# A change to a kernel

A Trainium2 kernel in raw Bass. Each change is traced through the code before it is run; then its result is given, and at the end why.

## The inputs

From the reference program:

~~~python
D_MODEL = 1024
BATCH = 1
SEQ = 512
DEPTH = 2
N_EVEN = (DEPTH + 1) // 2
N_ODD = DEPTH // 2
EPS = 1e-6
ROPE_THETA = 10000.0
NEG_INF = -1e30
TINY = 1e-30
FORCE_SCORE = 1e9
Q_BLOCK = 128
S5_WIDTH = D_MODEL // 2
S5_GROUP = 16
S5_GROUPS = S5_WIDTH // S5_GROUP
S5_STATE = 64
DT_MIN = 1e-3
DT_MAX = 1e-1
MLA_HEADS = 4
MLA_NOPE = 128
MLA_ROPE = 64
MLA_V = 128
MLA_WIDTH = MLA_HEADS * MLA_V
MLA_KV_RANK = D_MODEL // 4
MLA_Q_RANK = 3 * MLA_KV_RANK
EVEN_SPLITS = (S5_WIDTH, S5_WIDTH, MLA_Q_RANK, MLA_KV_RANK, MLA_ROPE, MLA_WIDTH)
EVEN_IN = sum(EVEN_SPLITS)
EVEN_MIX = S5_WIDTH + MLA_WIDTH
NSA_HEADS = 8
NSA_GROUPS = 2
NSA_REP = NSA_HEADS // NSA_GROUPS
NSA_DIM = 128
NSA_WIDTH = NSA_HEADS * NSA_DIM
NSA_KV = NSA_GROUPS * NSA_DIM
CMP_LEN = 32
CMP_STRIDE = 16
CMP_HIDDEN = 256
SEL_BLOCK = 64
SEL_TOP = 16
SEL_Q_CHUNK = 32
WINDOW = 512
ODD_SPLITS = (NSA_WIDTH, NSA_KV, NSA_KV, NSA_KV, NSA_KV, NSA_KV, NSA_KV, 3 * NSA_HEADS, NSA_WIDTH)
~~~

The reference program's inputs, by name, type and shape:

~~~text
x: float32 [1, 512, 1024]
c: float32 [1, 1024]
positions: int32 [1, 512]
pre_norm_g: float32 [2, 1024]
post_norm_g: float32 [2, 1024]
w_ada: float32 [2, 1024, 3072]
b_ada: float32 [2, 3072]
ev_w_in: float32 [1, 1024, 2624]
ev_lam_re: float32 [1, 32, 64]
ev_lam_im: float32 [1, 32, 64]
ev_log_dt: float32 [1, 32]
ev_b_re: float32 [1, 32, 64, 16]
ev_b_im: float32 [1, 32, 64, 16]
ev_c_re: float32 [1, 32, 16, 64]
ev_c_im: float32 [1, 32, 16, 64]
ev_d_skip: float32 [1, 32, 16]
ev_w_glu: float32 [1, 512, 512]
ev_b_glu: float32 [1, 512]
ev_q_norm_g: float32 [1, 768]
ev_kv_norm_g: float32 [1, 256]
ev_w_uq: float32 [1, 768, 768]
ev_w_ukv: float32 [1, 256, 1024]
ev_w_out: float32 [1, 1024, 1024]
od_w_in: float32 [1, 1024, 3608]
od_cmp_k_pe: float32 [1, 32, 128]
od_cmp_k_w1: float32 [1, 4096, 256]
od_cmp_k_w2: float32 [1, 256, 128]
od_cmp_v_pe: float32 [1, 32, 128]
od_cmp_v_w1: float32 [1, 4096, 256]
od_cmp_v_w2: float32 [1, 256, 128]
od_w_out: float32 [1, 1024, 1024]
~~~

## The kernel

This version passes the check below. Parts that the changes do not touch are left out, as marked.

~~~python
import concourse.bass as bass
from concourse import mybir
from contextlib import ExitStack
import math
import numpy as np
F32 = mybir.dt.float32
F32R = mybir.dt.float32r
I32 = mybir.dt.int32
ALU = mybir.AluOpType
ACT = mybir.ActivationFunctionType
AX = mybir.AxisListType
P = 128
S = 512
# ... lines 14 to 28 left out
HN, GN, REP, DN = 8, 2, 4, 128
# ... lines 30 to 58 left out
def build_trunk(nc, t):
    with ExitStack() as ctx:
# ... lines 61 to 167 left out
        zT = at(14336, HN, S)
# ... lines 169 to 178 left out
        rt1, th1 = at(23152, 2, S), at(24176, 2, S)
# ... lines 180 to 232 left out
        colchunks("wout1", t["od_w_out"][0], 0, 1024)
# ... lines 234 to 241 left out
        SPLIT = [key for key, _, _ in loads if key[0] in ("wout0", "kc", "vc", "ks", "vs", "kw", "vw", "q", "w1", "z", "wout1")]
# ... lines 243 to 249 left out
        def split_high(act, a, key):
            n = sorder[key]
            w_ready(act, key)
            if n >= 2:
                name, count = last_use(SPLIT[n - 2])
                act.wait_ge(sem[name], count)
            for ks in (slice(0, KD // 2), slice(KD // 2, KD)):
                a.copy(hi(key)[:, ks, :], slot(key)[:, ks, :]).then_inc(sem["w_hi"], 1)
        def split_low(dve, v, key):
            for e, ks in enumerate((slice(0, KD // 2), slice(KD // 2, KD))):
                dve.wait_ge(sem["w_hi"], 2 * sorder[key] + e + 1)
                v.tensor_tensor(lo(key)[:, ks, :], slot(key)[:, ks, :], hi(key)[:, ks, :].bitcast(F32), ALU.subtract).then_inc(sem["w_lo"], 1)
        def next_split(n):
            if n == 0 or PJ1[n] == ("gate",) or PJ1[n][-1] % 2:
                return None
            key = weights1(PJ1[n])
            if PJ1[n - 1] != ("gate",) and weights1(PJ1[n - 1]) == key:
                return None
            return SPLIT[sorder[key] + 1]
# ... lines 269 to 299 left out
        def last_use(key):
# ... lines 301 to 313 left out
            if kind in ("wout0", "wout1"):
# ... lines 315 to 330 left out
                for where, src in pieces:
                    sp.dma_start(slot(key)[:, :, where], src).then_inc(sem[f"w_loaded{n % RING}"], 16)
                if n == RING - 1:
                    sp.dma_start(xr[:], xin).then_inc(sem["x_loaded"], 16)
                if key == ("wout0", 3):
                    sp.wait_ge(sem["cqT_done"], 8)
                    sp.dma_start(xr[:], xin).then_inc(sem["x_loaded"], 16)
            for i in range(NT):
                sp.wait_ge(sem["out_res"], 2 * (NT + i + 1))
                sp.dma_start(out[i], xr[:, i, :]).then_inc(sem["stored"], 16)
            sp.wait_ge(sem["stored"], 16 * NT)
        @block.gpsimd
        def _(pool):
            g = nc.gpsimd
            chain = [0]
            def link(ins):
                chain[0] += 1
                ins.then_inc(sem["pool_chain"], 1)
                pool.wait_ge(sem["pool_chain"], chain[0])
            link(g.memset(ident[:], 0.0))
            g.affine_select(out=ident[:], in_=ident[:], compare_op=ALU.not_equal, fill=1.0, base=0,
                            pattern=[[-1, P]], channel_multiplier=1).then_inc(sem["ident_ready"], 1)
            link(g.memset(swap[:], 0.0))
            link(g.affine_select(out=swap[:], in_=swap[:], compare_op=ALU.not_equal, fill=-1.0, base=-64,
                                 pattern=[[-1, P]], channel_multiplier=1))
            g.affine_select(out=swap[:], in_=swap[:], compare_op=ALU.not_equal, fill=1.0, base=64,
                            pattern=[[-1, P]], channel_multiplier=1).then_inc(sem["ident_ready"], 1)
            g.memset(ones[:], 1.0).then_inc(sem["masks_ready"], 1)
            g.memset(neghalf[:], -0.5).then_inc(sem["masks_ready"], 1)
            link(g.memset(cmaskb[:], 0.0))
            g.affine_select(out=cmaskb[:], in_=cmaskb[:], compare_op=ALU.is_ge, fill=NEG, base=0,
                            pattern=[[-1, P]], channel_multiplier=1).then_inc(sem["masks_ready"], 1)
            link(g.memset(cmpmask[:], 0.0))
            g.affine_select(out=cmpmask[:], in_=cmpmask[:], compare_op=ALU.is_ge, fill=NEG, base=-(CL - 1),
                            pattern=[[P, NT], [-CS, NCMP]], channel_multiplier=1).then_inc(sem["masks_ready"], 1)
            link(g.memset(valid[:], 1.0))
            g.affine_select(out=valid[:], in_=valid[:], compare_op=ALU.is_ge, fill=0.0, base=-(CL - 1),
                            pattern=[[P, NT]], channel_multiplier=1).then_inc(sem["masks_ready"], 1)
            pool.wait_ge(sem["ident_ready"], 2)
            g.tensor_copy(identb[:], ident[:]).then_inc(sem["masks_ready"], 1)
            pool.wait_ge(sem["masks_ready"], 2)
            def rstd(l):
                for i in range(NT):
                    pool.wait_ge(sem["msq_done"], NT * l + i + 1)
                    g.tensor_tensor(rsx[:, i:i + 1], msx[:, i:i + 1], neghalf[:, 0:1], ALU.pow).then_inc(sem["rstd_ready"], 1)
            def residual(l):
                for i in range(NT):
                    pool.wait_ge(sem["out_msq"], NT * l + i + 1)
                    g.tensor_tensor(rso[:, i:i + 1], mso[:, i:i + 1], neghalf[:, 0:1], ALU.pow).then_inc(sem["out_rstd"], 1)
                    pool.wait_ge(sem["out_gpg"], 2 * (NT * l + i) + 1)
                    if l == 0 and i == 0:
                        pool.wait_ge(sem["x_loaded"], 32)
                    g.tensor_tensor(xr[:, i, 0:512], xr[:, i, 0:512], (otmp, otmp1)[l][:, i % 2, 0:512], ALU.add).then_inc(sem["out_res"], 1)
            rstd(0)
            pool.wait_ge(sem["stT_done"], 4)
            g.memset(TP, 0.0).then_inc(sem["T_zero"], 1)
            pool.wait_ge(sem["cq_msq"], 1)
            g.tensor_tensor(rst_c, msq_c, neghalf[:], ALU.pow).then_inc(sem["cq_rstd"], 1)
            pool.wait_ge(sem["cq_rstd"], 1)
            for i in range(NT):
                g.tensor_scalar(cqt[:, i, 0:QR], cqt[:, i, 0:QR], rst_c[:, i:i + 1], MSCALE, ALU.mult, ALU.mult).then_inc(sem["cq_scaled"], 1)
                g.tensor_scalar(cqt[:, i, QR:D], cqt[:, i, QR:D], rst_c[:, 4 + i:5 + i], None, ALU.mult).then_inc(sem["cq_scaled"], 1)
            def silu2(z, tanh, n, first, f0=0):
                for f in range(f0, f0 + n):
                    pool.wait_ge(sem["th_act"], first + f - f0 + 1)
                    link(g.tensor_scalar(tanh[:, f % 2, :], tanh[:, f % 2, :], 1.0, None, ALU.add))
                    g.tensor_tensor(z[:, f, :], z[:, f, :], tanh[:, f % 2, :], ALU.mult).then_inc(sem["z_pool"], 1)
            silu2(zaT, th, 4, 0)
            silu2(zbT, th, 4, 4)
            residual(0)
            rstd(1)
            silu2(zT, th1, 4, 8)
            g.memset(vc, 0.0).then_inc(sem["pad_ready"], 1)
            pool.wait_ge(sem["hid_done"], 2)
            g.memset(PcT.rearrange("p h n -> p (h n)"), 0.0).then_inc(sem["pad_ready"], 1)
            silu2(zT, th1, 4, 12, 4)
            residual(1)
        @block.scalar
        def _(act):
            a = nc.scalar
            chain = [0]
            def link(ins):
                chain[0] += 1
                ins.then_inc(sem["act_chain"], 1)
                act.wait_ge(sem["act_chain"], chain[0])
            X = lambda n: small[0:32, NPW + n, :]
            act.wait_ge(sem["colT_done"], 1)
            a.activation(sct[:], bank[0][:, 0:KD], ACT.Tanh, scale=0.5).then_inc(sem["sc_ready"], 1)
            act.wait_ge(sem["lam_loaded"], 48)
            a.activation(dtc, dtc, ACT.Exp).then_inc(sem["lam_exp"], 1)
            act.wait_ge(sem["lam_red"], 1)
            a.activation(X(9), X(2), ACT.Exp).then_inc(sem["lam_exp"], 1)
            a.activation(small[0:32, iX + 2, :], X(2), ACT.Exp, scale=float(L)).then_inc(sem["lam_exp"], 1)
            act.wait_ge(sem["half_ready"], 1)
            act.wait_ge(sem["lam_red"], 2)
            a.activation(X(7), X(5), ACT.Sin).then_inc(sem["lam_sin"], 1)
            a.activation(X(8), X(6), ACT.Sin, scale=-1.0, bias=halfpi[0:32, :]).then_inc(sem["lam_sin"], 1)
            vec = [(V_PRE, t["pre_norm_g"].rearrange("l (k p) -> (l k) p", p=P)),
                   (V_BADA, t["b_ada"].rearrange("l (k p) -> (l k) p", p=P)),
                   (V_POST, t["post_norm_g"].rearrange("l (k p) -> (l k) p", p=P)),
                   (V_QN, t["ev_q_norm_g"].rearrange("l (k p) -> (l k) p", p=P)),
                   (V_KVN, t["ev_kv_norm_g"].rearrange("l (k p) -> (l k) p", p=P)),
                   (V_BGLU, t["ev_b_glu"].rearrange("l (k p) -> (l k) p", p=P)),
                   (V_DSK, t["ev_d_skip"][0].rearrange("(k a) h -> k (a h)", k=4))]
            for r, src in vec:
                act.dma_start(rows[r:r + src.shape[0], :], src).then_inc(sem["vec_loaded"], 16)
            for b in range(2):
                act.dma_start(perows[CL * b:CL * b + CL, :], t[("od_cmp_k_pe", "od_cmp_v_pe")[b]][0]).then_inc(sem["vec_loaded"], 16)
            act.dma_start(cst[:], t["cst"]).then_inc(sem["const_loaded"], 16)
            act.dma_start(posi, t["positions"].to_broadcast([P, S])).then_inc(sem["pos_loaded"], 16)
            act.dma_start(BA[0:64], t["ev_b_re"][0].rearrange("g p h -> p g h")).then_inc(sem["s5_loaded"], 16)
            act.dma_start(BA[64:128], t["ev_b_im"][0].rearrange("g p h -> p g h")).then_inc(sem["s5_loaded"], 16)
            act.dma_start(CN[:, :, 0:64], t["ev_c_re"][0].rearrange("(f a) h p -> (a h) f p", f=4)).then_inc(sem["s5_loaded"], 16)
            act.dma_start(CN[:, :, 64:128], t["ev_c_im"][0].rearrange("(f a) h p -> (a h) f p", f=4)).then_inc(sem["s5_loaded"], 16)
            for e in range(2):
                act.dma_start(wkpe[:, :, 64 * e:64 * e + 64], cols(ev_in, 0, KD, EV_KPE, EV_KPE + RO)).then_inc(sem["small_w_loaded"], 16)
            act.dma_start(wgate[:], cols(od_in, 0, KD, OD_GATE, OD_GATE + 3 * HN)).then_inc(sem["small_w_loaded"], 16)
            for b in range(2):
                act.dma_start(w2[:, b], cols(t[("od_cmp_k_w2", "od_cmp_v_w2")[b]][0], 0, 2, 0, DN)).then_inc(sem["small_w_loaded"], 16)
            def squares(l):
                for i in range(NT):
                    if l == 0 and i == 0:
                        act.wait_ge(sem["x_loaded"], 16)
                    if l == 1:
                        act.wait_ge(sem["out_res"], 2 * (i + 1))
                        act.wait_ge(sem["out_sq"], 2 * NT)
                        if i:
                            act.wait_ge(sem["ssq_done"], NT + i)
                    a.activation((hT[:, 2 * i:2 * i + 2, :] if l == 0 else sqj).rearrange("p k n -> p (k n)"), xr[:, i, :], ACT.Square, accum_out=ssx[:, i:i + 1]).then_inc(sem["ssq_done"], 1)
            def sines(n, sin_out, cos_out, sgn, r_ap, abs_ap):
                act.wait_ge(sem["tab_abs"], n + 1)
                a.activation(sin_out, r_ap, ACT.Sin, scale=sgn).then_inc(sem["tab_sin"], 1)
                a.activation(cos_out, abs_ap, ACT.Sin, scale=-1.0, bias=halfpi[:]).then_inc(sem["tab_cos"], 1)
            squares(0)
            def mod_rows(d0, d1):
                for d in range(d0, d1):
                    act.wait_ge(sem["mod_done"], 2 * d + 2)
                    if d >= 2:
                        act.wait_ge(sem["mcol_done"], d - 1)
                    a.copy(mrow[0:1, d % 2, :], bank[7 * (d % 2)][0:1, :]).then_inc(sem["mrow_act"], 1)
            mod_rows(0, R0)
            act.wait_ge(sem["const_loaded"], 16)
            sines(0, tabM[:, 1, :], tabM[:, 0, :], cst[:, 3:4], ra, rk)
            for b in range(4):
                n = min(16, NPW - 16 * b)
                act.wait_ge(sem["stT_done"], b + 1)
# ... lines 477 to 592 left out
            def mix_high(l, f, mix):
                if l == 0 and f < 4:
                    act.wait_ge(sem["ya_ready"], f + 1)
                else:
                    act.wait_ge(sem["o_dve"], f - 3 if l == 0 else MH + f + 1)
                a.copy(hTr[:, f, :], mix[:, f, :]).then_inc(sem["mix_hi"], 1)
            def attend(l, units, n0, Pb, PTb, nP, mix):
                N, per = len(units), len(units) // (MH, HN)[l]
                for n in range(N + 6):
                    if l == 0 and 2 <= n < 6:
                        mix_high(0, n - 2, mix)
                    if n >= 6 and (n - 5) % per == 0:
                        mix_high(l, (n - 5) // per - 1 + (4, 0)[l], mix)
                    if n < N:
                        h, i, b = units[n]
                        w = P * (i + 1)
                        act.wait_ge(sem["s_max"], n0 + n + 1)
                        if n >= nP:
                            act.wait_ge(sem["pt_done"], n0 + n - nP + 1)
                        a.activation(Pb[:, n % nP, 0:w], bank[SB[n % 3]][:, 0:w], ACT.Exp, bias=smax[:, n % 4:n % 4 + 1],
                                     accum_out=ssum[:, n % 4:n % 4 + 1]).then_inc(sem["s_exp"], 1)
                    m = n - 2
                    if 0 <= m < N and m % 2 == 0:
                        w = P * (units[m][1] + 1)
                        act.wait_ge(sem["pt_done"], n0 + m + 1)
                        if m >= 2:
                            act.wait_ge(sem["pv_done"], n0 + m - 1)
                        a.copy(PTb[:, m % 2, 0:w], bank[TB[m % 2]][:, 0:w]).then_inc(sem["pt_act"], 1)
            act.wait_ge(sem["rope_done"], 3)
            split_high(act, a, SPLIT[0])
            attend(0, U0, 0, Pm, PT, 3, mixT)
            for n in range(1, 5):
                split_high(act, a, SPLIT[n])
            def y_squares(l):
                for e in range(2):
                    for i in range(NT):
                        if e == 0:
                            act.wait_ge(sem["out_half"], l + 1)
                        else:
                            act.wait_ge(sem["out_done"], NT * l + i + 1)
                        n = NT * e + i
                        if n:
                            act.wait_ge(sem["out_sq"], 2 * NT * l + n)
                        a.activation(sqj[:, 0, :], bank[2 * i + e][:, :], ACT.Square, accum_out=sso[:, n:n + 1]).then_inc(sem["out_sq"], 1)
            y_squares(0)
            squares(1)
            for j in range(2):
                act.wait_ge(sem["gpg_done"], 3 + j)
                a.copy(gpg[:, 512 * j:512 * j + 512], bank[6 + j][:, :]).then_inc(sem["gpg_ready"], 1)
            act.wait_ge(sem["xn_ready"], 2 * NT)
            act.dma_start(th1[:, 0, :].bitcast(I32), t["positions"].to_broadcast([P, S])).then_inc(sem["pos_loaded"], 16)
            split_high(act, a, SPLIT[5])
            a.copy(wgate_hi[:], wgate[:]).then_inc(sem["gate_w"], 1)
            hT_tiles(1)
            sines(1, tabN[:, 1, :], tabN[:, 0, :], cst[:, 2:3], rt1[:, 0, :], rt1[:, 1, :])
            n0 = NJ0
            def hidden():
                for b in range(2):
                    src = bank[4 + b][0:NB, 0:CH].rearrange("p (e n) -> p e n", e=2)
                    for key in [("w1", b, j) for j in range(1, 4)] + [("w1", 1, 0) if b == 0 else ("z", 0)]:
                        split_high(act, a, key)
                    act.wait_ge(sem["hid_done"], b + 1)
                    a.copy(hid[b][0:NB], src).then_inc(sem["hid_sq"], 1)
                    a.activation(hsq[b][0:NB], src, ACT.Square).then_inc(sem["hid_sq"], 1)
                for b in range(2):
                    act.wait_ge(sem["hid_arg"], b + 1)
                    a.activation(hsq[b][0:NB], hsq[b][0:NB], ACT.Tanh, scale=C_GELU).then_inc(sem["hid_tanh"], 1)
            for n, tile in enumerate(PJ1):
# ... lines 661 to 681 stand in the diff
                        a.activation(pc, pc, ACT.Exp).then_inc(sem["cs_exp"], 1)
                if kind in ("v", "gate", "z"):
                    pj_wait(n0 + n)
                if kind == "v":
                    a.copy((vs, vw)[tile[1]][:, tile[2], :], b[:, 0:256]).then_inc(sem["v_act"], 1)
                elif kind == "gate":
                    a.activation(gT[0:3 * HN], b[0:3 * HN, :], ACT.Tanh, scale=0.5).then_inc(sem["gate_act"], 1)
                elif kind == "z":
                    z_tile(n0 + n, b, zT, th1, tile[1], 8 + tile[1])
            split_high(act, a, ("wout1", 1))
            act.wait_ge(sem["pad_ready"], 2)
            for h in range(HN):
                act.wait_ge(sem["cpt_done"], h + 1)
                a.copy(PcT[0:NCMP, h, :], bank[h % 2][0:NCMP, :]).then_inc(sem["cpt_act"], 1)
            attend(1, U1, N0, Pm1, PT1, 3, mix1)
            for j in range(2, 4):
                split_high(act, a, ("wout1", j))
            y_squares(1)
        @block.vector
        def _(dve):
            v = nc.vector
            chain = [0]
            def link(ins):
                chain[0] += 1
                ins.then_inc(sem["dve_chain"], 1)
                dve.wait_ge(sem["dve_chain"], chain[0])
            X = lambda n: small[0:32, NPW + n, :]
            v.memset(halfpi[:], math.pi / 2).then_inc(sem["half_ready"], 1)
            v.memset(small[0:32, iP, :], 1.0).then_inc(sem["dve_chain"], 1)
            for r in (iP + TAPS, iF + L, iC + L):
                v.memset(small[0:32, r, :], 0.0).then_inc(sem["dve_chain"], 1)
            for r in (iF, iC):
                v.memset(small[0:32, r, :], 1.0).then_inc(sem["dve_chain"], 1)
            chain[0] += 6
            def reduce_angle(k, r, ang, absr):
                link(v.tensor_scalar(k, ang, 1.0 / TWO_PI, MAGIC, ALU.mult, ALU.add))
                link(v.tensor_scalar(k, k, MAGIC, None, ALU.subtract))
                link(v.scalar_tensor_tensor(r, k, -PI_A, ang, ALU.mult, ALU.add))
                link(v.scalar_tensor_tensor(r, k, -PI_B, r, ALU.mult, ALU.add))
                link(v.scalar_tensor_tensor(r, k, -PI_C, r, ALU.mult, ALU.add))
                link(v.tensor_scalar(r, r, PI_SAFE, -PI_SAFE, ALU.min, ALU.max))
                return v.scalar_tensor_tensor(absr, r, -1.0, r, ALU.mult, ALU.max)
            dve.wait_ge(sem["sc_ready"], 1)
            link(v.scalar_tensor_tensor(sc[:], sct[:], 1.0, bank[0][:, 0:KD], ALU.add, ALU.mult))
            v.tensor_scalar(sc[:], sc[:], 0.5, None, ALU.mult).then_inc(sem["sc_ready"], 1)
            dve.wait_ge(sem["lam_exp"], 1)
            v.tensor_scalar(X(2), X(0), dtc, None, ALU.mult).then_inc(sem["lam_red"], 1)
            link(v.tensor_scalar(X(3), X(1), dtc, None, ALU.mult))
            reduce_angle(X(4), X(5), X(3), X(6)).then_inc(sem["lam_red"], 1)
            def mean_squares(l):
                for i in range(NT):
                    dve.wait_ge(sem["ssq_done"], NT * l + i + 1)
                    v.tensor_scalar(msx[:, i:i + 1], ssx[:, i:i + 1], 1.0 / D, EPS, ALU.mult, ALU.add).then_inc(sem["msq_done"], 1)
            def normalise(l, dst):
                for i in range(NT):
                    dve.wait_ge(sem["rstd_ready"], NT * l + i + 1)
                    v.tensor_scalar(dst[:, i, :], xr[:, i, :], rsx[:, i:i + 1], None, ALU.mult).then_inc(sem["xn_ready"], 1)
            tt = [at(oD + 2048 + 256 * q, 4, NP_) for q in range(4)]
            def cmul(o_re, o_im, a_re, a_im, b_re, b_im, n, last=False):
                T0, T1, T2, T3 = (q[0:32, 0:n, :] for q in tt)
                v.tensor_tensor(T0, a_re, b_re, ALU.mult).then_inc(sem["dve_chain"], 1)
                v.tensor_tensor(T1, a_im, b_im, ALU.mult).then_inc(sem["dve_chain"], 1)
                v.tensor_tensor(T2, a_re, b_im, ALU.mult).then_inc(sem["dve_chain"], 1)
                chain[0] += 3
                link(v.tensor_tensor(T3, a_im, b_re, ALU.mult))
                v.tensor_tensor(o_re, T0, T1, ALU.subtract).then_inc(sem["dve_chain"], 1)
                chain[0] += 1
# ... lines 749 to 1012 left out
            split_low(dve, v, SPLIT[0])
            attend(0, U0, 0, Pm, PT, 3, MH, mixT, zbT, False)
            mix_low(0, 7, mixT)
            for n in range(1, 5):
                split_low(dve, v, SPLIT[n])
# ... lines 1018 to 1020 left out
                    link(v.tensor_tensor(mso[:, i:i + 1], sso[:, i:i + 1], sso[:, NT + i:NT + i + 1], ALU.add))
                    v.tensor_scalar(mso[:, i:i + 1], mso[:, i:i + 1], 1.0 / D, EPS, ALU.mult, ALU.add).then_inc(sem["out_msq"], 1)
                    dve.wait_ge(sem["gpg_ready"], 2 * (l + 1))
                    dve.wait_ge(sem["out_rstd"], NT * l + i + 1)
                    if i >= 2:
                        dve.wait_ge(sem["out_res"], 2 * (NT * l + i - 1))
                    v.scalar_tensor_tensor(tmp[:, i % 2, 0:512], bank[2 * i][:, :], rso[:, i:i + 1], gpg[:, 0:512], ALU.mult, ALU.mult).then_inc(sem["out_gpg"], 1)
                    v.scalar_tensor_tensor(tmp[:, i % 2, 512:], bank[2 * i + 1][:, :], rso[:, i:i + 1], gpg[:, 512:], ALU.mult, ALU.mult).then_inc(sem["out_gpg"], 1)
                    dve.wait_ge(sem["out_gpg"], 2 * (NT * l + i + 1))
                    if l == 0 and i == 0:
                        dve.wait_ge(sem["x_loaded"], 32)
                    v.tensor_tensor(xr[:, i, 512:], xr[:, i, 512:], tmp[:, i % 2, 512:], ALU.add).then_inc(sem["out_res"], 1)
            output(0, otmp)
            mean_squares(1)
            normalise(1, xn1)
            split_low(dve, v, SPLIT[5])
            hT_tiles(1)
            dve.wait_ge(sem["gate_w"], 1)
            v.tensor_tensor(wgater[:], wgate[:], wgate_hi[:].bitcast(F32), ALU.subtract).then_inc(sem["gate_w"], 1)
            dve.wait_ge(sem["pos_loaded"], 32)
            ang = th1[:, 0, :]
            link(v.tensor_copy(rt1[:, 1, :], ang.bitcast(I32)))
            link(v.tensor_scalar(ang, rt1[:, 1, :], cst[:, 0:1], None, ALU.mult))
            reduce_angle(rt1[:, 1, :], rt1[:, 0, :], ang, rt1[:, 1, :]).then_inc(sem["tab_abs"], 1)
            dve.wait_ge(sem["tab_cos"], 2)
            link(v.tensor_scalar(tabN[:, 2:4, :].rearrange("p a n -> p (a n)"), tabN[:, 0:2, :].rearrange("p a n -> p (a n)"), NSCALE, None, ALU.mult))
            n0 = len(PJ0)
            rt = (rt1[:, 0, :], rt1[:, 1, :])
            for n, tile in enumerate(PJ1):
                kind, b = tile[0], bank[n % 4]
                if kind != "z" and next_split(n):
                    split_low(dve, v, next_split(n))
                if tile[0] == "q" and tile[1] in (1, 2):
                    b2 = tile[1] - 1
                    dve.wait_ge(sem["R_hi"], b2 + 1)
                    v.tensor_tensor(Rr[:, b2, :], R[b2].rearrange("p l g n -> p (l g n)"), R_high[:, b2, :].bitcast(F32), ALU.subtract).then_inc(sem["R_lo"], 1)
                if kind in ("cmp", "k", "q"):
                    dve.wait_ge(sem["pj_done"], n0 + n + 1)
                if kind == "cmp":
                    kv, gg = tile[1:]
                    for e in range(2):
                        ins = v.tensor_tensor(R[kv][:, CS * e:CS * e + CS, gg, :],
                                              b[:, CS * e:CS * e + CS * NCMP].rearrange("p (n l) -> p l n", l=CS),
                                              peT[:, CL * kv + CS * e:CL * kv + CS * e + CS].unsqueeze(2).to_broadcast([P, CS, NCMP]), ALU.add)
                        ins.then_inc(sem["kc_ready"], 1)
                elif kind == "k":
                    rope((ksT, kwT)[tile[1]][:, tile[2], :], b[:, :], tabN[:, 2, :], tabN[:, 3, :], 64, rt).then_inc(sem["rope1"], 1)
                    dve.wait_ge(sem["rope1"], sum(x[0] in ("k", "q") for x in PJ1[:n + 1]))
                elif kind == "q":
                    rope(qT[:, tile[1], :], b[:, :], tabN[:, 0, :], tabN[:, 1, :], 64, rt).then_inc(sem["rope1"], 1)
                    dve.wait_ge(sem["rope1"], sum(x[0] in ("k", "q") for x in PJ1[:n + 1]))
            for key in SPLIT[sorder[("w1", 0, 1)]:sorder[("z", 0)] + 1]:
                split_low(dve, v, key)
            dve.wait_ge(sem["gT_done"], 1)
            v.tensor_scalar(gates.rearrange("p i n -> p (i n)"), bank[6][:, 0:NT * 3 * HN], 0.5, 0.5, ALU.mult, ALU.add).then_inc(sem["gate_ready"], 1)
            for b in range(2):
                dve.wait_ge(sem["hid_sq"], 2 * (b + 1))
                hv, qv = hid[b][0:NB], hsq[b][0:NB]
                link(v.tensor_scalar(qv, qv, 0.044715, 1.0, ALU.mult, ALU.add))
                v.tensor_tensor(qv, qv, hv, ALU.mult).then_inc(sem["hid_arg"], 1)
            for b in range(2):
                hv, qv = hid[b][0:NB], hsq[b][0:NB]
                dve.wait_ge(sem["hid_tanh"], b + 1)
                v.scalar_tensor_tensor(hv, qv, 1.0, hv, ALU.add, ALU.mult).then_inc(sem["hid_ready"], 1)
            split_low(dve, v, ("z", 1))
            split_low(dve, v, ("z", 2))
            dve.wait_ge(sem["cmp_done"], 1)
            ends = lambda j: tabN[:, j, CL - 1:CL - 1 + CS * (NCMP - 1) + 1:CS].unsqueeze(1).to_broadcast([P, GN, NCMP])
# ... lines 1089 to 1095 stand in the diff
                ng, sm_, rr = cstat[:, 0, :], cstat[:, 1, :], cstat[:, 2, :]
                dve.wait_ge(sem["cs_done"], b + 1)
                link(v.tensor_tensor(pc4, bank[6 + b][:, 0:496].rearrange("p (r i n) -> p r i n", r=REP, i=NT),
                                     cmpmask[:].unsqueeze(1).to_broadcast([P, REP, NT, NCMP]), ALU.add))
                link(v.reduce_max(ng, Pc[b], AX.X, negate=True))
                v.tensor_tensor(Pc[b], Pc[b], ng.unsqueeze(2).to_broadcast([P, 16, NCMP]), ALU.add).then_inc(sem["cs_sub"], 1)
                dve.wait_ge(sem["cs_exp"], b + 1)
                link(v.reduce_sum(sm_, Pc[b], AX.X))
                link(v.tensor_scalar(sm_, sm_, TINY, None, ALU.max))
                link(v.reciprocal(rr, sm_))
                r4 = rr.rearrange("p (r i) -> p r i", r=REP)
                link(v.tensor_tensor(r4, r4, valid[:].unsqueeze(1).to_broadcast([P, REP, NT]), ALU.mult))
                gt = gates[:, :, 3 * REP * b:3 * REP * (b + 1):3].rearrange("p i r -> p r i")
# ... lines 1109 to 1115 stand in the diff
                split_low(dve, v, ("wout1", j))
            output(1, otmp1)
        @block.tensor
        def _(pe):
            m = nc.tensor
            pe.wait_ge(sem["ident_ready"], 2)
            pe.wait_ge(sem["c_loaded"], 16)
            m.transpose(bank[0][:, 0:KD], rows[0:KD, :], ident[0:KD, 0:KD]).then_inc(sem["colT_done"], 1)
            def mod_row(d):
                if d >= 2:
                    pe.wait_ge(sem["mrow_act"], d - 1)
                for j in (2 * d, 2 * d + 1):
                    key = ("ada", 0, j)
                    w_ready(pe, key)
                    for k in range(KD):
                        ins = m.matmul(bank[7 * (d % 2)][0:1, 256 * (j % 2):256 * (j % 2) + 256], sc[:, k:k + 1], slot(key)[:, k, :],
                                       start=k == 0, stop=k == KD - 1)
                    ins.then_inc(sem["mod_done"], 1)
            def mod_cols(d):
                pe.wait_ge(sem["mrow_act"], d + 1)
                for f in range(4):
                    ins = m.transpose(bank[1][:, 4 * d + f:4 * d + f + 1], mrow[0:1, d % 2, P * f:P * f + P], ident[0:1, 0:1])
                ins.then_inc(sem["mcol_done"], 1)
            pe.wait_ge(sem["sc_ready"], 2)
            mod_row(0)
            for d in range(1, R0):
                mod_row(d)
                mod_cols(d - 1)
                if d == 1:
                    pe.wait_ge(sem["vec_loaded"], 144)
                    m.transpose(bank[6][:, 0:V_N], rows[0:V_N, :], ident[0:V_N, 0:V_N]).then_inc(sem["colT_done"], 1)
                    m.transpose(bank[6][:, 128:192], perows[:, :], ident[0:64, 0:64]).then_inc(sem["colT_done"], 1)
            pe.wait_ge(sem["pw_ready"], 1)
            for j in range(NPW):
                ins = m.transpose(bank[2 + j // 16][0:64, 32 * (j % 16):32 * (j % 16) + 32], small[0:32, j, :], ident[0:32, 0:32])
                if j % 16 == 15 or j == NPW - 1:
                    ins.then_inc(sem["stT_done"], 1)
            pe.wait_ge(sem["s5_loaded"], 64)
            pe.wait_ge(sem["col_ready"], 2)
            for f in range(4):
                ins = m.transpose(bank[6][:, P * f:P * f + P], CN[:, f, :], ident[:])
            ins.then_inc(sem["CT_done"], 1)
            pe.wait_ge(sem["st_act"], 4)
            m.matmul(bank[2][:, :], swap[:], BA.rearrange("p g h -> p (g h)"), start=True, stop=True).then_inc(sem["BB_done"], 1)
            pe.wait_ge(sem["C_act"], 2)
            m.matmul(bank[3][:, :], swap[:], C1.rearrange("p g h -> p (g h)"), start=True, stop=True).then_inc(sem["CT_done"], 1)
            for d in range(R0, 6):
                mod_row(d)
                mod_cols(d - 1)
            mod_cols(5)
            def gate_rows(l):
                pe.wait_ge(sem["mod_ready"], 3 + 3 * l)
                if l == 0:
                    pe.wait_ge(sem["C_act"], 3)
                else:
                    pe.wait_ge(sem["out_gpg"], 2 * NT)
                for k in range(KD):
                    ins = m.matmul(bank[6 + k // 4][:, P * (k % 4):P * (k % 4) + P], gcol[:, l, k:k + 1].to_broadcast([P, P]), ident[:], start=True, stop=True)
                    if k % 4 == 3:
                        ins.then_inc(sem["gpg_done"], 1)
            def x_transposes(l, src):
                for k in range(KD):
                    if l == 0 and k == 0:
                        pe.wait_ge(sem["B_ready"], 1)
                        pe.wait_ge(sem["st_act"], 4)
                    if l == 0 and k == 1:
                        pe.wait_ge(sem["mod_ready"], 1)
                    if l == 1 and k == 0:
# ... lines 1184 to 1393 left out
                                ins.then_inc(sem["out_done"], 1)
                            elif j == 1 and i == NT - 1:
                                ins.then_inc(sem["out_half"], 1)
                    if j in (0, 2):
                        ins.then_inc(sem["wo_used"], 1)
            output(0)
            gate_rows(1)
            x_transposes(1, xn1)
            def pj1_free(n):
                if n < 4:
                    pe.wait_ge(sem[("hT_act", "hT_dve")[n % 2]], 4 + n // 2 + 3)
                    return
                done = PJ1[:n - 3]
                kind = PJ1[n - 4][0]
                count = sum(x[0] == kind for x in done)
                if kind == "cmp":
                    pe.wait_ge(sem["kc_ready"], 2 * count)
                elif kind in ("k", "q"):
                    pe.wait_ge(sem["rope1"], sum(x[0] in ("k", "q") for x in done))
                elif kind == "v":
                    pe.wait_ge(sem["v_act"], count)
                elif kind == "gate":
                    pe.wait_ge(sem["gate_act"], 1)
                else:
                    pe.wait_ge(sem["th_act"], 8 + count)
            def hidden():
                for b in range(2):
                    pe.wait_ge(sem["R_lo"], b + 1)
                    for j in range(4):
                        key = ("w1", b, j)
                        pe.wait_ge(sem["w_lo"], 2 * sorder[key] + 2)
                        for l in range(8):
                            ls = slice(NB * (8 * j + l), NB * (8 * j + l) + NB)
                            ins = three(bank[4 + b][0:NB, 0:CH], R_high[:, b, ls], Rr[:, b, ls],
                                        hi(key)[:, l, :], lo(key)[:, l, :], j + l == 0, j == 3 and l == 7)
                        if j < 3:
                            ins.then_inc(sem["w1_used"], 1)
                    ins.then_inc(sem["hid_done"], 1)
            def compressed():
                pe.wait_ge(sem["small_w_loaded"], 80)
                for b in range(2):
                    pe.wait_ge(sem["hid_ready"], b + 1)
                    for e in range(2):
                        ins = m.transpose(bank[6 + b][:, 64 * e:64 * e + NB], hid[b][0:NB, e, :], ident[0:NB, 0:NB])
                    ins.then_inc(sem["hidT_done"], 1)
                pe.wait_ge(sem["hidT_act"], 2)
                for e in range(2):
                    ins = m.matmul(bank[4][:, 0:NB], w2[:, 0, e, :], hidT[0][:, e, :], start=e == 0, stop=e == 1)
                ins.then_inc(sem["cmp_done"], 1)
                for g in range(GN):
                    for e in range(2):
                        ins = m.matmul(bank[5][0:NCMP, DN * g:DN * g + DN], hidT[1][:, e, NCMP * g:NCMP * g + NCMP], w2[:, 1, e, :],
                                       start=e == 0, stop=e == 1)
                ins.then_inc(sem["cmp_done"], 1)
            def compressed_scores():
                pe.wait_ge(sem["cmp_rope"], 1)
                pe.wait_ge(sem["rope1"], 12)
                for g in range(GN):
                    for r in range(REP):
                        for i in range(NT):
                            c0 = NCMP * (NT * r + i)
                            ins = m.matmul(bank[6 + g][:, c0:c0 + NCMP], qT[:, REP * g + r, P * i:P * i + P], kcT[:, g, :], start=True, stop=True)
                    ins.then_inc(sem["cs_done"], 1)
            for n, tile in enumerate(PJ1):
                if tile == ("z", 0):
                    hidden()
                    pe.wait_ge(sem["gate_act"], 1)
# ... lines 1461 to 1470 stand in the diff
                if kind == "gate":
                    pe.wait_ge(sem["gate_w"], 2)
                else:
                    key = weights1(tile)
                    pe.wait_ge(sem["w_lo"], 2 * sorder[key] + 2)
                for k in range(KD):
                    if n == 0:
                        pe.wait_ge(sem["h_lo"], k + 1)
                    first, last = k == 0, k == KD - 1
                    if kind == "gate":
                        ins = three(b[0:3 * HN, :], wgate_hi[:, k, :], wgater[:, k, :], hTr[:, k, :], hlo1r[:, k, :], first, last)
                    elif kind == "v":
                        ts = slice(P * tile[2], P * tile[2] + P)
                        ins = three(b[:, 0:256], hTr[:, k, ts], hlo1r[:, k, ts], hi(key)[:, k, :], lo(key)[:, k, :], first, last)
                    else:
                        fs = slice(P * (tile[-1] % 2), P * (tile[-1] % 2) + P)
                        ins = three(b[:, :], hi(key)[:, k, fs], lo(key)[:, k, fs], hTr[:, k, :], hlo1r[:, k, :], first, last)
                ins.then_inc(sem["pj_done"], 1)
            pe.wait_ge(sem["th_act"], 16)
            for h in range(HN):
                if h % REP == 0:
                    pe.wait_ge(sem["cs_scaled"], h // REP + 1)
                if h >= 2:
                    pe.wait_ge(sem["cpt_act"], h - 1)
                for i in range(NT):
                    ins = m.transpose(bank[h % 2][0:NCMP, P * i:P * i + P], Pc[h // REP][:, NT * (h % REP) + i, :], ident[:])
                ins.then_inc(sem["cpt_done"], 1)
            def scores1(dst, h, i, b, w):
                m.matmul(dst[:, 0:w], qT[:, h, P * i:P * i + P], (ksT, kwT)[b][:, h // REP, 0:w], start=True, stop=False)
            def extra(dst, h, i):
                m.matmul(dst, vc[:, h // REP, :], PcT[:, h, P * i:P * i + P], start=True, stop=False)
            pe.wait_ge(sem["v_act"], 8)
            pe.wait_ge(sem["cmp_act"], 1)
            pe.wait_ge(sem["cpt_act"], HN)
            attend(U1, N0, scores1, Pm1, PT1, HN, MH, lambda h, b, j: (vs, vw)[b][:, j, DN * (h // REP):DN * (h // REP) + DN], extra)
            output(1)
_INS = ['x', 'c', 'positions', 'pre_norm_g', 'post_norm_g', 'w_ada', 'b_ada', 'ev_w_in', 'ev_lam_re', 'ev_lam_im', 'ev_log_dt',
        'ev_b_re', 'ev_b_im', 'ev_c_re', 'ev_c_im', 'ev_d_skip', 'ev_w_glu', 'ev_b_glu', 'ev_q_norm_g', 'ev_kv_norm_g', 'ev_w_uq',
        'ev_w_ukv', 'ev_w_out', 'od_w_in', 'od_cmp_k_pe', 'od_cmp_k_w1', 'od_cmp_k_w2', 'od_cmp_v_pe', 'od_cmp_v_w1', 'od_cmp_v_w2',
        'od_w_out']
def _constants():
    f = np.float32
    half_n, half_m = DN // 2, RO // 2
    inv = lambda half: (f(10000.0) ** (-np.arange(half, dtype=f) / f(half))).astype(f)
    p = np.arange(P)
    return np.stack([inv(half_n)[p % half_n], inv(half_m)[p % half_m], np.where(p < half_n, f(1), f(-1)),
                     np.where(p % RO < half_m, f(1), f(-1))], axis=1).astype(f)
def kernel(**inputs):
    import numpy as _np
    import concourse.bacc as _bacc
    from concourse import mybir as _mybir
    from concourse.bass_utils import run_bass_kernel_spmd as _run
    nc = _bacc.Bacc("TRN2", target_bir_lowering=False, num_devices=1)
    arrays, t = {}, {}
    for name in _INS:
        a = _np.ascontiguousarray(inputs[name])
        arrays[f"in_{name}"] = a
        t[name] = nc.dram_tensor(f"in_{name}", a.shape, _mybir.dt.from_np(a.dtype), kind="ExternalInput").ap()
    arrays["in_cst"] = _constants()
    t["cst"] = nc.dram_tensor("in_cst", (P, 4), F32, kind="ExternalInput").ap()
    t["out"] = nc.dram_tensor("out_0", (1, S, D), F32, kind="ExternalOutput").ap()
    build_trunk(nc, t)
    r = _run(nc, [arrays], core_ids=[0])
    return r.results[0]["out_0"]
~~~

## The check

Each version is built for the chip and then run in the instruction-level simulator with its race detector on. The run must end, and the outputs must be finite and agree with the reference within bounds. A version can fail by a data race, a semaphore race, a deadlock, NaN or inf, wrong values, a read of memory that it has not written, or a refusal by the build. The simulator fills memory that was never written with NaN and refuses most reads of bytes that still belong to an earlier tile.

## Change 1, to the kernel above

~~~diff
--- before.py
+++ after.py
@@ -661,21 +661,20 @@
                 kind, b = tile[0], bank[n % 4]
                 if tile == ("z", 0):
                     hidden()
-                if next_split(n) and tile != ("z", 4):
+                if next_split(n):
                     split_high(act, a, next_split(n))
                 if tile == ("q", 0):
                     for b2 in range(2):
                         act.wait_ge(sem["kc_ready"], 4 * b2 + 4)
                         a.copy(R_high[:, b2, :], R[b2].rearrange("p l g n -> p (l g n)")).then_inc(sem["R_hi"], 1)
-                if tile == ("z", 4):
+                if tile == ("z", 3):
                     for b2 in range(2):
                         act.wait_ge(sem["hidT_done"], b2 + 1)
                         a.copy(hidT[b2], bank[6 + b2][:, 0:P].rearrange("p (e n) -> p e n", e=2)[:, :, 0:NB]).then_inc(sem["hidT_act"], 1)
-                    split_high(act, a, next_split(n))
                     act.wait_ge(sem["cmp_done"], 2)
                     act.wait_ge(sem["pad_ready"], 1)
                     a.mul(vc[0:NCMP].rearrange("p g n -> p (g n)"), bank[5][0:NCMP, 0:GN * DN], 0.5).then_inc(sem["cmp_act"], 1)
-                if tile == ("z", 6):
+                if tile == ("z", 5):
                     for g in range(GN):
                         act.wait_ge(sem["cs_sub"], g + 1)
                         pc = Pc[g].rearrange("p a n -> p (a n)")
@@ -1089,7 +1088,6 @@
             kx = bank[4][:, 0:62].rearrange("p (g n) -> p g n", g=GN)
             rope(kcT, kx, ends(2), ends(3), 64, tuple(kct[:, j, :].rearrange("p (g n) -> p g n", g=GN) for j in range(2)), 0.5).then_inc(sem["cmp_rope"], 1)
             split_low(dve, v, ("z", 3))
-            split_low(dve, v, ("wout1", 0))
             dve.wait_ge(sem["gate_ready"], 1)
             for b in range(GN):
                 pc4 = Pc[b].rearrange("p (r i) n -> p r i n", r=REP)
@@ -1109,7 +1107,8 @@
                 link(v.tensor_tensor(r4, r4, gt, ALU.mult))
                 v.tensor_tensor(Pc[b], Pc[b], rr.unsqueeze(2).to_broadcast([P, 16, NCMP]), ALU.mult).then_inc(sem["cs_scaled"], 1)
             dve.wait_ge(sem["z_pool"], 16)
-            split_low(dve, v, ("wout1", 1))
+            for j in range(2):
+                split_low(dve, v, ("wout1", j))
             attend(1, U1, N0, Pm1, PT1, 3, HN, mix1, zT, True)
             mix_low(1, 7, mix1)
             for j in range(2, 4):
@@ -1461,10 +1460,10 @@
                     for i in range(NT):
                         ins = m.transpose(bank[6][:, 24 * i:24 * i + 24], gT[0:24, P * i:P * i + P], ident[0:24, 0:24])
                     ins.then_inc(sem["gT_done"], 1)
-                if tile == ("z", 4):
+                if tile == ("z", 3):
                     pe.wait_ge(sem["gate_ready"], 1)
                     compressed()
-                if tile == ("z", 6):
+                if tile == ("z", 5):
                     compressed_scores()
                 pj1_free(n)
                 kind, b = tile[0], bank[n % 4]
~~~

### Trace

1. Hunks in order.
 - ACT, `PJ1` loop: the special case that kept `("z", 4)` out of the general `split_high` goes.
 - ACT: the block that copies `bank[6 + b2]` to `hidT`, waits for `cmp_done` 2 and `pad_ready` 1 and writes `vc` from `bank[5]` moves from tile `("z", 4)` to `("z", 3)`. Its inner `split_high` goes.
 - ACT: the `cs_sub`/`cs_exp` block moves from `("z", 6)` to `("z", 5)`.
 - DVE: `split_low` of `("wout1", 0)` leaves the place before the compressed softmax.
 - DVE: that split returns after `z_pool` 16, in a loop over j = 0, 1.
 - PE: `gate_ready` plus `compressed()` moves to `("z", 3)`, and `compressed_scores()` to `("z", 5)`.

2. Split order on ACT. `next_split(n)` returns None for odd z tiles. By the order of names in `SPLIT`, the even z tiles 0, 2, 4, 6 give `("z", 1)`, `("z", 2)`, `("z", 3)`, `("wout1", 0)`. The old code split `("z", 3)` inside the tile 4 block and the new code does it at the top of tile 4, so the sequence of `w_hi` increments is unchanged. The buffer reused for `("z", 3)` is that of `("z", 1)`, last read by PE tile 3. PE issues tile 3 before tile 4, so this wait can be met if tile 3 runs.

3. Split order on DVE. Old order: z1, z2, rope, z3, wout1 0, softmax, wout1 1. New order: z1, z2, rope, z3, softmax, wout1 0, wout1 1. The `w_lo` sequence is the same. Would the old position have been safe now? ACT makes the high half of `("wout1", 0)` at tile 6, after it has waited for `cs_sub` at tile 5. DVE waiting for that half before `cs_sub` would have closed a cycle. The move opens it: `cs_sub` comes before `split_low(dve, v, ("wout1", j))`.

4. PE at tile 3. It first waits for `gate_ready` 1; DVE makes it from `gT_done`, which PE gives earlier, at the transposes of `gT`. `compressed()` waits for `hid_ready` 1 and 2. DVE gives these after `hid_tanh`, and ACT gives that at the end of `hidden()` at tile 0. Both precede tile 3. PE then transposes to banks 6 and 7 and waits for `hidT_act` 2.

5. Can ACT reach the copies at tile 3? It must finish z tiles 0, 1 and 2 first. PE tile 2 needs the low half of `("z", 1)`, which DVE makes right after `hid_ready`, from a high half that ACT made at tile 0. ACT's split of `("z", 2)` at tile 2 needs the last use of `("z", 0)`, that is PE tile 1. So ACT reaches tile 3, copies `hidT` twice and raises `hidT_act` to 2. PE then writes banks 4 and 5, and `cmp_done` reaches 2. Banks 4 and 5 were drained by ACT's copies in `hidden()`, behind `hid_sq`, then `hid_arg`, `hid_tanh` and `hid_ready`, so the overwrite is ordered.

6. ACT's next line at tile 3 is `act.wait_ge(sem["pad_ready"], 1)`. Who raises it? On Pool: `silu2(zT, th1, 4, 8)`, and only then `g.memset(vc, 0.0).then_inc(sem["pad_ready"], 1)`. The second increment is later still, behind the first on the same Pool stream. No other printed line raises it.

7. The `silu2` call by hand, with n = 4, first = 8, f0 = 0. It waits for `th_act` at `first + f - f0 + 1`.
 - f = 0 waits for 9.
 - f = 1 waits for 10.
 - f = 2 waits for 11.
 - f = 3 waits for 12.
 Pool reaches the `vc` memset only after the wait for 12.

8. Who raises `th_act` to 12? The body of `z_tile` is left out, but the count is fixed by printed users. `pj1_free` waits for `th_act` at `8 + count` to free the bank of the count-th z tile, and PE waits for 16 after all eight. So the layer 1 z tiles give 9 to 16, one each, and the fourth, tile 3, gives 12. Its call, `z_tile(n0 + n, b, zT, th1, tile[1], 8 + tile[1])`, stands at the end of the ACT iteration for tile 3, after the moved block. When ACT stands at `pad_ready`, `th_act` is 11.

9. Does anything break this? ACT waits at tile 3 for `pad_ready` 1. Pool waits in `silu2` f = 3 for `th_act` 12. Only ACT's later `z_tile` for tile 3 gives that. Before the change the wait stood at tile 4, when `z_tile` of tile 3 had already run, and so the same Pool order was harmless. Now the two queues hold each other, with no dependence on timing.

10. The others follow. PE can issue tiles 3 to 6, as far as its other waits let it. `pj1_free` for tile 7 needs `th_act` 12, and `("z", 3)` is never split high since ACT is stopped. DVE finishes the rope and then stops in `split_low` of `("z", 3)`. None of them can raise `pad_ready` or `th_act`.

11. The scores at tile 5, for completeness. `compressed_scores()` needs `cmp_rope`, which DVE gives after `cmp_done` 1, before any split that depends on tile 4. It writes banks 6 and 7 after the `hidT` reads, which `hidT_act` 2 covers, and after the gate read of bank 6, which `gate_ready` covers. ACT's wait for `cs_sub` at tile 5 would be met, as DVE needs only the high half of `("z", 3)` from tile 4. That part of the shift holds.

12. Weighing. The split order, the bank reuse and the score shift hold on the printed lines. The move of the `vc` block to tile 3 creates a certain two-engine cycle between ACT (`pad_ready` 1) and Pool (`th_act` 12). Nothing printed before it fails. The forecast is a deadlock.

Verdict before the run: it deadlocks (chance of passing: 3 in 100).

### Result

The version deadlocked.

~~~text
DeadlockException: Deadlock detected!
simulate(): machine quiescent with 55 timeline(s) still parked — deadlock:
  core 0 I-1054: parked on SemWait { wait: SyncWait { sync_type: semaphore, id: 228, ant_name: Some("pad_ready"), wait_mode: sem_ge_imm, wait_value: Some(1), wait_reg: None }, receive_overhead_ns: 8 }
  core 0 I-211: parked on SemWait { wait: SyncWait { sync_type: semaphore, id: 152, ant_name: Some("pj_done"), wait_mode: sem_ge_imm, wait_value: Some(68), wait_reg: None }, receive_overhead_ns: 0 }
  core 0 I-2617: parked on SemWait { wait: SyncWait { sync_type: semaphore, id: 233, ant_name: Some("w_hi"), wait_mode: sem_ge_imm, wait_value: Some(51), wait_reg: None }, receive_overhead_ns: 7 }
  core 0 I-346: parked on SemWait { wait: SyncWait { sync_type: semaphore, id: 154, ant_name: Some("th_act"), wait_mode: sem_ge_imm, wait_value: Some(12), wait_reg: None }, receive_overhead_ns: 35 }
[cut]
~~~

## Trying a fix

Steps 6 to 9 found the fault: the message shows `pad_ready` parked at 1 and `th_act` at 12, before its cut. Pool must clear `vc` after count 11, available when ACT finishes tile 2. An earlier clear would drop more of the old ordering.

~~~diff
--- before.py
+++ after.py
@@ -400,6 +400,7 @@
             residual(0)
             rstd(1)
-            silu2(zT, th1, 4, 8)
+            silu2(zT, th1, 3, 8)
             g.memset(vc, 0.0).then_inc(sem["pad_ready"], 1)
+            silu2(zT, th1, 1, 11, 3)
             pool.wait_ge(sem["hid_done"], 2)
             g.memset(PcT.rearrange("p h n -> p (h n)"), 0.0).then_inc(sem["pad_ready"], 1)
~~~

The first call waits for 9 to 11, and the second, with f0 = 3, waits for 11 + 3 - 3 + 1 = 12, so every tile is still multiplied once in order. ACT gives 11 before the moved block. Count 11 also follows both hidden products and `hid_ready`. The risk is that bytes of `vc` have an older user finished only at tile 3, as the layout is left out, or a hidden race in the earlier scores. Both seem less likely than a pass. Chance of passing: 88 in 100.

The patched version passed the check.

The pass confirms that the cycle is gone and that the patched order is free of reported races; it was not run on a chip. The patch cures the fault and keeps every hunk. Only the order of the memset behind count 12 is given up. "Pool must clear `vc` after count 11" is too strong: any clear that does not need count 12 breaks the cycle. That count 11 precedes the moved block rests on the left-out `z_tile`.

## Why change 1 failed

A queue cannot pass a wait whose increment depends on its own later instruction. The rule follows from the code. In the first passing kernel, ACT's wait stood at tile `("z", 4)`, after `z_tile` for tile 3, and this protected Pool's order. The Trainium skill's page on debugging hangs names unsatisfiable semaphore waits as a usual cause, so a chip would hang too (not run).

The trace in hindsight. The forecast was right. Steps 6 to 9 decided it.

Step 10 is loose: "PE can issue tiles 3 to 6" holds only through its proviso, "as far as its other waits let it". Tile 6 uses key `("z", 3)`, which the same step says is never split high, so its `w_lo` wait cannot be met. PE gets through tile 5 at most and stops at tile 6, before the `pj1_free` of tile 7 that the step cites. The cycle is unaffected.

Step 8 rested on the left-out body of `z_tile`, and step 2 on that of `last_use`. The parked wait for count 12 agrees with step 8. ACT's `cs_sub` block at tile 5 did not run in the failing version; it ran in the patched version, whose pass agrees with step 11.

To carry over. When a block holding a wait moves earlier on one queue, find the increment on the other queue and list every wait ahead of it there; check that none needs, directly or through other queues, an increment that the first queue makes only after the moved wait.
